# A change to a kernel

A Trainium2 kernel in Tile. Each change is traced through the code before it is run; then its result is given, and at the end why.

## The inputs

From the reference program:

~~~python
D_MODEL = 1024
BATCH = 1
SEQ = 512
DEPTH = 2
HG_HEADS = 4
HG_DIM = 64
HG_WIDTH = HG_HEADS * HG_DIM
HG_CHUNK = 64
ATT_HEADS = 4
ATT_DIM = 64
ATT_WIDTH = ATT_HEADS * ATT_DIM
IDX_HEADS = 8
IDX_DIM = 64
TOPK_MAX = 256
Q_BLOCK = 128
ROPE_THETA = 10000.0
SSM_HEADS = 8
SSM_HEADDIM = 64
SSM_WIDTH = SSM_HEADS * SSM_HEADDIM
SSM_GROUPS = 2
SSM_STATE = 128
SSM_CONV = 4
SSM_CHUNK = 128
CONV_CH = SSM_WIDTH + 2 * SSM_GROUPS * SSM_STATE
MIX_WIDTH = HG_WIDTH + ATT_WIDTH + SSM_WIDTH
IN_SPLITS = (HG_WIDTH, HG_WIDTH, HG_WIDTH, HG_WIDTH,
             ATT_WIDTH, ATT_DIM, ATT_DIM, IDX_HEADS * IDX_DIM, IDX_DIM, IDX_HEADS,
             SSM_WIDTH, CONV_CH, SSM_HEADS)
IN_WIDTH = (4 * HG_WIDTH + ATT_WIDTH + 2 * ATT_DIM + IDX_HEADS * IDX_DIM + IDX_DIM + IDX_HEADS
            + SSM_WIDTH + CONV_CH + SSM_HEADS)
D_FF = 2816
EPS = 1e-6
NEG_BIG = -1e30
kernel_name = "hybrid_hgrn2_dsa_ssd_macaron_adaln"
_drawn_inputs = setup_inputs
def setup_inputs(seed: int = 0) -> dict:
    key = jax.random.key(seed)
    ks = jax.random.split(key, 24)
    f32 = jnp.float32
    def nrm(k, shape, s):
        return jax.random.normal(k, shape, f32) * s
    x = nrm(ks[0], (BATCH, SEQ, D_MODEL), 1.0)
    c = nrm(ks[1], (BATCH, D_MODEL), 1.0)
    w_ada = nrm(ks[2], (DEPTH, D_MODEL, 9 * D_MODEL), 0.5 * D_MODEL ** -0.5)
    b_ada = nrm(ks[3], (DEPTH, 9 * D_MODEL), 0.02)
    norm_g = 1.0 + nrm(ks[4], (DEPTH, 3, D_MODEL), 0.05)
    w_ffn_gu = nrm(ks[5], (DEPTH, 2, D_MODEL, 2 * D_FF), D_MODEL ** -0.5)
    w_ffn_down = nrm(ks[6], (DEPTH, 2, D_FF, D_MODEL), D_FF ** -0.5)
    w_in = nrm(ks[7], (DEPTH, D_MODEL, IN_WIDTH), D_MODEL ** -0.5)
    w_out = nrm(ks[8], (DEPTH, MIX_WIDTH, D_MODEL), MIX_WIDTH ** -0.5)
    lb_logits = nrm(ks[9], (DEPTH, HG_WIDTH), 1.0)
    hg_norm_g = 1.0 + nrm(ks[10], (DEPTH, HG_WIDTH), 0.05)
    idx_k_norm_g = 1.0 + nrm(ks[11], (DEPTH, IDX_DIM), 0.05)
    idx_k_norm_b = nrm(ks[12], (DEPTH, IDX_DIM), 0.01)
    conv_w = nrm(ks[13], (DEPTH, SSM_CONV, CONV_CH), SSM_CONV ** -0.5)
    conv_b = nrm(ks[14], (DEPTH, CONV_CH), 0.01)
    dt0 = jnp.exp(jax.random.uniform(ks[15], (DEPTH, SSM_HEADS), f32, math.log(1e-3), math.log(1e-1)))
    dt_bias = dt0 + jnp.log(-jnp.expm1(-dt0))
    a_log = jnp.log(jax.random.uniform(ks[16], (DEPTH, SSM_HEADS), f32, 1.0, 16.0))
    d_skip = 1.0 + nrm(ks[17], (DEPTH, SSM_HEADS), 0.1)
    ssm_norm_g = 1.0 + nrm(ks[18], (DEPTH, SSM_WIDTH), 0.05)
    final_norm_g = 1.0 + nrm(ks[19], (D_MODEL,), 0.05)
    return {"x": x, "c": c, "w_ada": w_ada, "b_ada": b_ada, "norm_g": norm_g,
            "w_ffn_gu": w_ffn_gu, "w_ffn_down": w_ffn_down, "w_in": w_in, "w_out": w_out,
            "lb_logits": lb_logits, "hg_norm_g": hg_norm_g, "idx_k_norm_g": idx_k_norm_g,
            "idx_k_norm_b": idx_k_norm_b, "conv_w": conv_w, "conv_b": conv_b, "dt_bias": dt_bias,
            "a_log": a_log, "d_skip": d_skip, "ssm_norm_g": ssm_norm_g, "final_norm_g": final_norm_g}
def setup_inputs(seed=0):
    import zlib
    import numpy as np
    out = dict(_drawn_inputs(seed))
    spreads = {}
    factors = {'hg_norm_g': 7.421,
     'idx_k_norm_g': 8.0,
     'idx_k_norm_b': 8.0,
     'conv_b': 8.0,
     'd_skip': 3.173,
     'ssm_norm_g': 3.647}
    for name, (base, spread) in spreads.items():
        noise = np.random.default_rng([zlib.crc32(name.encode()), seed]).standard_normal(out[name].shape)
        drawn = base * np.exp(spread * noise) if base else spread * noise
        out[name] = __import__('jax').numpy.asarray(drawn.astype(out[name].dtype))
    for name, factor in factors.items():
        out[name] = (out[name] * factor).astype(out[name].dtype)
    return out
~~~

## The kernel

This version passes the check below. Parts that the changes do not touch are left out, as marked.

~~~python
import math
from contextlib import ExitStack
import numpy as np
import concourse.bacc as bacc
import concourse.bass as bass
import concourse.tile as tile
from concourse import mybir
from concourse.bass_utils import run_bass_kernel_spmd
F32 = mybir.dt.float32
F32R = mybir.dt.float32r
U8 = mybir.dt.uint8
AF = mybir.ActivationFunctionType
OP = mybir.AluOpType
AX = mybir.AxisListType
P = 128
D = 1024
S = 512
NF = D // P
NB = S // P
DEPTH = 2
DFF = 2816
NJ = DFF // P
EPS = 1e-6
NEG = -1e30
GONE = -3e38
TOPK = 128
IH = 8
# ... lines 28 to 37 stand in the diff
IDXLAT = 5.0
HP = 500
ORD = 'thas'
DORD = 'hiqvcCG'
HOLD = 2.5
RES = 4
EXLAT = 2.5
PTLAT = 4.5
STLAT = 10.0
DTAT = 'st'
IDXV = (1,)
LVE = 'VV'
LDG = 0
MTLAT = 12.0
KDLAT = 5.0
FP = (2,)
KT = (7, 10)
KO = (2, 3, 4, 5, 6, 7)
SLOTS = {"H": 16, "A": 14, "B": 9, "C": 18}
WBUF = 3
GF = (10, 11, 12)
NU = 18
DSPLIT = ((0, 6), (6, 11))
LEVELS = (64, 32, 16, 8, 4, 2, 1)
C_UP, C_LOW, C_NEG, C_COSF, C_SINF, C_COST, C_SINT, C_END = 0, 128, 256, 384, 896, 1408, 1536, 1664
V_BADA, V_NG, V_HGG, V_SSG, V_CW, V_CB, V_DS, V_END = 0, 72, 96, 98, 102, 134, 142, 146
R_KG, R_KB, R_DTB, R_ALOG, R_END = 0, 64, 128, 136, 144
def body(nc, tc, A):
    ctx = ExitStack()
    with ctx:
        pool = lambda name, bufs, **kw: ctx.enter_context(tc.tile_pool(name=name, bufs=bufs, **kw))
        cp = pool("consts", 1)
        wp = pool("weights", 4)
        ap = pool("acts", 1)
        sp = pool("small", 2)
        pm = pool("psmm", 2, space=bass.MemoryType.PSUM)
        pq = pool("pssm", 2, space=bass.MemoryType.PSUM)
        V, ACT, PE, GP = nc.vector, nc.scalar, nc.tensor, nc.gpsimd
        def act(tag, name, dt=F32, shape=(P, S)):
            return ap.tile(list(shape), dt, name=name, tag="act" + tag, bufs=SLOTS[tag])
        def mm(name, shape=(P, S)):
            return pm.tile(list(shape), F32, name=name, tag="mm")
        def sm(name, shape=(P, S)):
            return pq.tile(list(shape), F32, name=name, tag="sm", bufs=6)
        def pair(name):
            return [sm(name) for _ in range(2)]
        def blk(b):
            return slice(b * P, (b + 1) * P)
        with tc.high_priority(0):
            ident = cp.tile([P, P], F32, name="ident")
            nc.sync.dma_start(ident, A["ident"])
            cT = cp.tile([P, NF], F32, name="cT")
            nc.sync.dma_start(cT, A["cT"])
            vec = [cp.tile([P, V_END], F32, name=f"vec{l}") for l in range(DEPTH)]
# ... lines 92 to 100 stand in the diff
        negm = cst[:, C_NEG:C_NEG + P]
        cosF = cst[:, C_COSF:C_COSF + S]
        sinF = cst[:, C_SINF:C_SINF + S]
        cosT = cst[:, C_COST:C_COST + P].rearrange("p (b i) -> p b i", b=NB)
        sinT = cst[:, C_SINT:C_SINT + P].rearrange("p (b i) -> p b i", b=NB)
        fng = cp.tile([P, NF], F32, name="fng")
        masks = cp.tile([P, len(LEVELS), NB * 64], U8, name="masks")
        lbl = cp.tile([P, DEPTH, 2], F32, name="lbl")
        rows = [cp.tile([P, R_END], F32, name=f"rows{l}") for l in range(DEPTH)]
        def late_constants():
            nc.sync.dma_start(cst, A["cst"])
            nc.sync.dma_start(vec[1], A["vecs"][1])
            nc.sync.dma_start(fng, A["fng"])
            nc.sync.dma_start(lbl, A["lbl"])
            for l in range(DEPTH):
                nc.sync.dma_start(rows[l], A["rows"][l])
        ones = cp.tile([P, P], F32, name="ones")
        V.memset(ones, 1.0)
        mhalf = cp.tile([P, 16], F32, name="mhalf")
        V.memset(mhalf, -0.5)
        cond = cp.tile([P, NF], F32, name="cond")
        with tc.high_priority(0):
            ACT.activation(cond, cT, AF.Silu)
            crow = cp.tile([P, 2, S], F32, name="crow")
            for h in range(2):
                ps = mm("crowp")
                for k in range(4):
                    PE.transpose(ps[:, blk(k)], cond[:, 4 * h + k:4 * h + k + 1].to_broadcast([P, P]), ident)
                ACT.activation(crow[:, h], ps, AF.Copy)
        hst = [[cp.tile([P, P], F32, name=f"hst{i}{f}") for f in range(2)] for i in range(2)]
        for t in hst[0] + hst[1]:
            GP.memset(t, 0.0)
        lbs = cp.tile([P, DEPTH, 2, 2], F32, name="lbs")
# ... lines 134 to 140 stand in the diff
            V.tensor_add(t0, e0, e1)
            V.reciprocal(t0, t0)
            V.tensor_mul(e0, e0, t0)
            V.tensor_mul(e1, e1, t0)
            V.tensor_sub(lbs[:, 0, 0], e0, e0)
            V.tensor_add(t0, e0, e1)
            V.tensor_sub(lbs[:, 1, 0], t0, e0)
            for l in range(DEPTH):
                V.tensor_scalar(lbs[:, l, 1], lbs[:, l, 0], -1.0, 1.0, op0=OP.mult, op1=OP.add)
        mod = [cp.tile([P, NU, 4], F32, name=f"mod{l}") for l in range(DEPTH)]
# ... lines 151 to 189 stand in the diff
        ssq_t = {}
        def sumsq(f, h=slice(0, S), tag="C", eng=GP):
            sq = act(tag, "sq")
            ACT.activation(sq[:, h], X[f][:, h], AF.Square)
            if f == 0:
                ssq_t["t"] = sq
            else:
                (eng if f < NF - 1 else V).tensor_add(ssq_t["t"][:, h], ssq_t["t"][:, h], sq[:, h])
        def update(f, ps, gate, nxt, done, h=slice(0, S)):
            V.scalar_tensor_tensor(X[f][:, h], ps[:, h], gate, X[f][:, h], op0=OP.mult, op1=OP.add)
            if done:
                sumsq(f, h)
            if nxt:
                xsplit(*nxt, f)
        def scaled_x(f, h):
            ACT.activation(X[f][:, h], X[f][:, h], AF.Copy, scale=fng[:, f:f + 1])
        def finish(h, prb):
            rb = act("C", "rb", shape=(P, HS))
            ACT.activation(rb, prb, AF.Copy)
            for f in range(0, NF, 2):
                t = act("C", "fin", shape=(P, 2, HS))
                V.tensor_mul(t[:, 0], X[f][:, h], prb)
                if f in FP:
                    GP.tensor_mul(t[:, 1], X[f + 1][:, h], rb)
                else:
                    V.tensor_mul(t[:, 1], X[f + 1][:, h], prb)
                (nc.sync, nc.scalar)[f // 2 % 2].dma_start(A["out"][:, f:f + 2, h], t)
        def rstd(bs, tag):
            n = len(bs)
            ps = tag("msps", (P, n))
            for i, b in enumerate(bs):
                PE.matmul(ps[:, i:i + 1], ssq_t["t"][:, blk(b)], ones[:, 0:1], start=True, stop=True)
            rs = sp.tile([P, n], F32, name="rs")
            ssq_t["mean"] = V.tensor_scalar(rs, ps, 1.0 / D, EPS, op0=OP.mult, op1=OP.add).ins
            GP.tensor_tensor(rs, rs, mhalf[:, :n], op=OP.pow)
            return rs
        def spread_rows(rs, tag):
            n = rs.shape[-1]
            rb = tag("rsb", (P, n * P))
            for i in range(n):
                PE.transpose(rb[:, blk(i)], rs[:, i:i + 1].to_broadcast([P, P]), ident)
            return rb
        def first_tiles():
            hh = [act("H", "hhi", F32R) for f in range(NF)]
            hl = [act("H", "hlo", F32R) for f in range(NF)]
            return hh, hl
        ahead = []
        def xsplit(l, i, f):
            hi, lo = act("H", "xhi", F32R), act("H", "xlo", F32R)
            g = gsc[l][:, i, f:f + 1]
            ACT.activation(hi, X[f], AF.Copy, scale=g)
            V.scalar_tensor_tensor(lo, X[f], g, hi.bitcast(F32), op0=OP.mult, op1=OP.subtract)
            ahead.append((hi, lo))
        def lead(l, i, ws, ps):
            ts = []
            if LDG:
                with tc.high_priority(WAHEAD):
                    for wh, wl, raw in ws:
                        r4 = raw.rearrange("p (a b m) -> p a b m", a=4, b=2)
                        GP.tensor_tensor(r4, r4,
                                         mod[l][:, i * 6:i * 6 + 4, 1::2][:, :, :, None].to_broadcast([P, 4, 2, P]),
                                         op=OP.mult)
                        r = act("A", "shw", shape=(P, P))
                        V.tensor_reduce(r, raw.rearrange("p (q m) -> p m q", q=NF), axis=AX.X, op=OP.add)
                        ts.append(r)
            else:
                with tc.high_priority(WAHEAD):
                    for wh, wl, raw in ws:
                        t = act("A", "shw", shape=(P, P))
                        V.tensor_scalar(t, raw[:, blk(0)], shift_of(l, i, 0), None, op0=OP.mult)
                        for q in range(1, NF):
                            V.scalar_tensor_tensor(t, raw[:, blk(q)], shift_of(l, i, q), t, op0=OP.mult, op1=OP.add)
                        ts.append(t)
            pb = sm("pb", (P, 2))
            with tc.manual_schedule(engines={mybir.EngineType.PE}):
                for k, (xh, xl) in enumerate(ahead):
                    if k == KR[0]:
                        rs = rstd(range(NB), sm)
                    if k == KR[1]:
                        rb = act("C", "rb")
                        ACT.activation(rb, spread_rows(rs, sm), AF.Copy)
                    for (wh, wl, _), p in zip(ws, ps):
                        mm3(p, wh[:, blk(k)], wl[:, blk(k)], xh, xl, k == 0, k == NF - 1)
            for c, t in enumerate(ts):
                PE.matmul(pb[:, c:c + 1], t, ones[:, 0:1], start=True, stop=True)
            ahead.clear()
            sb = sp.tile([P, 2], F32, name="sb")
            V.tensor_copy(sb, pb)
            hh, hl, tt = [], [], []
            with tc.manual_schedule(engines={mybir.EngineType.DVE}):
                for f in range(NF + 1):
                    if f < NF:
                        hi, t = act("H", "hhi", F32R), act("C", "ht")
                        V.scalar_tensor_tensor(t, X[f], gsc[l][:, i, f:f + 1], rb, op0=OP.mult, op1=OP.mult)
                        ACT.activation(hi, t, AF.Identity, bias=shift_of(l, i, f))
                        hh.append(hi)
                        tt.append(t)
                    if f:
                        lo = act("H", "hlo", F32R)
                        V.scalar_tensor_tensor(lo, tt[f - 1], shift_of(l, i, f - 1), hh[f - 1].bitcast(F32),
                                               op0=OP.add, op1=OP.subtract)
                        hl.append(lo)
            return hh, hl, sb, rb
        def weights(src, n, keep=False, eng=None):
            with tc.high_priority(max(0, min(WAHEAD, tc.cur_priority - floor[0]))):
                raw = wp.tile([P, n], F32, name="wraw", tag="wraw")
                nc.sync.dma_start(raw, src)
                hi = wp.tile([P, n], F32R, name="whi", tag="whi", bufs=WBUF)
                lo = wp.tile([P, n], F32R, name="wlo", tag="wlo", bufs=WBUF)
                ACT.activation(hi, raw, AF.Copy)
                (eng or V).tensor_sub(lo, raw, hi.bitcast(F32))
            return (hi, lo, raw) if keep else (hi, lo)
        clk = [0.0]
        def tick(us):
            clk[0] += us
        def weave(dense, chains):
            when = lambda e: e[0]() if callable(e[0]) else e[0]
            src, todo = [0.0, dense], [[0.0, g] for g in chains]
            while src or todo:
                live = todo + ([src] if src else [])
                e = next((e for e in live if when(e) <= clk[0]), None)
                if e is None:
                    e = min(live, key=when)
                    assert when(e) < math.inf
                    clk[0] = when(e)
                r = next(e[1], e)
                if r is not e:
                    e[0] = r if callable(r) else clk[0] + (r or 0.0)
                elif e is src:
                    src = None
                else:
                    todo.remove(e)
        def mm3(ps, wh, wl, xh, xl, first, last):
            tick(0.681)
            PE.matmul(ps, wh, xh, start=first, stop=False)
            PE.matmul(ps, wh, xl, start=False, stop=False)
# ... lines 326 to 398 stand in the diff
                        pg, pu = mm("pg"), sm("pu")
                        with tc.issue_after(floor[1]):
                            wg, wu = [weights(A["wgu"][l, w, j, g], 1024) for g in range(2)]
                        for (wh, wl), ps in ((wg, pg), (wu, pu)):
# ... lines 403 to 414 stand in the diff
                    hi = act("A", "ahi", F32R)
                    if jj % 2 == 0:
                        lo2 = act("B", "alo", F32R, (P, 2, S))
# ... lines 418 to 426 stand in the diff
                for f in range(NF):
                    pd = mm("pd")
                    ws = [weights(A["wdn"][l, w, hf, f, :, j0 * P:j1 * P], (j1 - j0) * P) for j0, j1 in DSPLIT]
                    def down(h, j0, j1):
                        for j in range(j0, j1):
                            g = j >= DSPLIT[1][0]
                            wh, wl = ws[g]
                            c = blk(j - DSPLIT[g][0])
                            mm3(pd[:, h], wh[:, c], wl[:, c], ah[j][:, h], al[j][:, h], j == 0, j == n - 1)
                    gate = gate_of(l, i, f)
                    if hf == 0 or nxt or f < NF - 1:
                        down(slice(0, S), 0, n)
                        update(f, pd, gate, nxt if hf else None, hf)
                        if hf and nxt is None:
                            scaled_x(f, slice(0, S))
                    else:
                        with tc.manual_schedule(engines={mybir.EngineType.PE}):
                            down(half(0), 0, n)
                            update(f, pd, gate, None, hf, half(0))
                            scaled_x(f, half(0))
                            pd = mm("pd")
                            down(half(1), 0, KT[0])
                            rs = rstd((0, 1), sm)
                            down(half(1), KT[0], KT[1])
                            prb = spread_rows(rs, sm)
                            down(half(1), KT[1], n)
                            update(f, pd, gate, None, hf, half(1))
                            rs = rstd((2, 3), sm)
                            scaled_x(f, half(1))
                            with tc.issue_after(ssq_t["mean"]):
                                finish(half(0), prb)
                            finish(half(1), spread_rows(rs, sm))
                    next(side, None)
# ... lines 460 to 463 left out
        def mixer(l, nxt):
            iqp = pair("pq")
            hh, hl, sb, rb = lead(l, 1, [weights(A["winF"][l, 2 + c], 1024, True) for c in range(2)], iqp)
            with tc.manual_schedule(engines={mybir.EngineType.PE}):
                mixer_woven(l, nxt, iqp, hh, hl, sb, rb)
        def mixer_woven(l, nxt, iqp, hh, hl, sb, rb):
            vc, rw = vec[l], rows[l]
            at = {}
# ... lines 472 to 474 left out
            def mark(k, lat):
                at[k] = clk[0] + lat
            def need(*ks):
                return lambda: max(at.get(k, math.inf) for k in ks)
# ... lines 479 to 482 left out
            def fm(c):
                wh, wl = weights(A["winF"][l, c], 1024, eng=GP if c in GF else None)
                ps = mm("pf")
                for k in range(NF):
                    mm3(ps, wh[:, blk(k)], wl[:, blk(k)], hh[k], hl[k], k == 0, k == NF - 1)
                    yield
                return ps
            def tm_group(name, n, kc, evac):
                ws = [weights(A[name][l, q], kc * n) for q in range(NF // kc)]
                for bp in range(2):
                    pp = mm("pt", (P, 2, n))
                    for kk in range(NF):
                        wh, wl = ws[kk // kc]
                        k = kk % kc
                        wk = slice(k * n, (k + 1) * n)
                        for u in range(2):
                            b = 2 * bp + u
                            o = pp[:, u]
                            first = kk == 0 and u == 0
                            last = kk == NF - 1 and u == 1
                            g = dict(skip_group_check=True)
                            PE.matmul(o, hh[kk][:, blk(b)], wh[:, wk], start=first, stop=False, **g)
                            PE.matmul(o, hl[kk][:, blk(b)], wh[:, wk], start=False, stop=False, **g)
                            PE.matmul(o, hh[kk][:, blk(b)], wl[:, wk], start=False, stop=last, **g)
# ... lines 507 to 509 left out
            def rope_fm(ps, c=None, tag="A"):
                raw = act(tag, "rraw")
                if c is None:
                    ACT.activation(raw, ps, AF.Copy)
                else:
                    tc.keep_in_program_order(V.tensor_mul(raw, ps, rb))
                    ACT.activation(raw, raw, AF.Identity, bias=sb[:, c:c + 1])
                o = act(tag, "rope")
                for q in range(4):
                    d = q ^ 1
                    nc.scalar.dma_start(o[32 * q:32 * q + 32], raw[32 * d:32 * d + 32])
                V.tensor_tensor(o, o, sinF, op=OP.mult)
                GP.tensor_tensor(raw, raw, cosF, op=OP.mult)
                V.tensor_add(o, o, raw)
                return o
            kv = sp.tile([P, NB, 208], F32, name="kv", bufs=1)
            ak, av, ik, iw, dtr = (kv[:, :, c0:c1] for c0, c1 in ((0, 64), (64, 128), (128, 192), (192, 200), (200, 208)))
            iqr, aqr, kr_ = [], [], []
            def keys():
                V.tensor_scalar(iw, iw, IH ** -0.5 * 64 ** -0.5, None, op0=OP.mult)
                mean = sp.tile([P, NB], F32, name="lnm")
                V.tensor_reduce(mean, ik, axis=AX.X, op=OP.add)
                V.tensor_scalar(mean, mean, 1.0 / 64, None, op0=OP.mult)
                V.tensor_tensor(ik, ik, bc(mean, NB, 64), op=OP.subtract)
                lsq = act("A", "lsq", shape=(P, NB, 64))
                ACT.activation(lsq, ik, AF.Square)
                var = sp.tile([P, NB], F32, name="lnv")
                V.tensor_reduce(var, lsq, axis=AX.X, op=OP.add)
                V.tensor_scalar(var, var, 1.0 / 64, EPS, op0=OP.mult, op1=OP.add)
                GP.tensor_tensor(var, var, mhalf[:, :NB], op=OP.pow)
                V.tensor_tensor(ik, ik, bc(var, NB, 64), op=OP.mult)
                V.tensor_tensor(ik, ik, rw[:, None, R_KG:R_KG + 64].to_broadcast([P, NB, 64]), op=OP.mult)
                V.tensor_tensor(ik, ik, rw[:, None, R_KB:R_KB + 64].to_broadcast([P, NB, 64]), op=OP.add)
                t1 = sp.tile([P, NB, 32], F32, name="rt1")
                for src in (ik, ak):
                    kr = act("A", "kr", shape=(P, NB, 2, 64))
                    x1, x2 = src[:, :, 0:32], src[:, :, 32:64]
                    o1, o2 = kr[:, :, 0, 0:32], kr[:, :, 0, 32:64]
                    V.tensor_tensor(t1, x2, sinT, op=OP.mult)
                    V.tensor_tensor(o1, x1, cosT, op=OP.mult)
                    V.tensor_tensor(o1, o1, t1, op=OP.subtract)
                    V.tensor_tensor(t1, x1, sinT, op=OP.mult)
                    V.tensor_tensor(o2, x2, cosT, op=OP.mult)
                    V.tensor_tensor(o2, o2, t1, op=OP.add)
                    ACT.activation(kr[:, :, 1], kr[:, :, 0], AF.Copy)
                    kr_.append(kr)
# ... lines 556 to 560 left out
            def d_forget():
                kf.append(act("B", "kf", shape=(P, 2, S)))
                lf.append(act("B", "lf", shape=(P, 2, S)))
                for f in range(2):
# ... lines 565 to 567 left out
                    ACT.activation(k_, ps, AF.Sigmoid, scale=-1.0)
                    ub = lbs[:, l, 1, f:f + 1]
                    V.tensor_scalar(l_, l_, ub, lbs[:, l, 0, f:f + 1], op0=OP.mult, op1=OP.add)
# ... lines 571 to 600 left out
            def d_conv():
                for f in range(NF):
                    ps = yield from fm(10 + f)
                    raw, t = act("C", "xraw"), act("C", "xbc")
# ... lines 605 to 637 left out
            def topk():
# ... lines 639 to 652 left out
                last = [0.0]
# ... lines 654 to 683 left out
            def select():
                for j in range(1, NB):
# ... lines 686 to 689 left out
                    for r in range(TOPK // 8):
                        first = V.max(m8, acc[:, :n])
# ... lines 692 to 709 left out
            def hgrn():
# ... lines 711 to 743 left out
                ready = clk[0] + 6.0
                for li, m in enumerate(LEVELS):
                    xl = cur
# ... lines 747 to 762 left out
                    ready = nready
# ... lines 764 to 786 left out
                last = clk[0] + KDLAT
                for b in range(NB):
                    yield need_pair(last)
                    last = clk[0] + STLAT
# ... lines 791 to 825 left out
                    sq = sp.tile([P, 4, 64], F32, name="hsq")
# ... lines 827 to 834 left out
            def attends():
# ... lines 836 to 838 left out
                for j in range(NB):
# ... lines 840 to 842 left out
                    bias = negm if j == 0 else selb[j][:, :n]
# ... lines 844 to 899 left out
            def ssd():
# ... lines 901 to 942 left out
                def decays(b):
# ... lines 944 to 974 left out
                    for g in range(2):
                        mt = mts[:, g]
                        for r in range(4):
# ... lines 978 to 981 left out
                            else:
                                ACT.activation(mt[:, r], pr[g][:, blk(r)], AF.Relu, scale=-1.0,
                                               bias=acs[:, b, h:h + 1])
# ... lines 985 to 987 left out
                def outputs(b, prev, xdt, bt, mts, ready):
# ... lines 989 to 1018 left out
                    for g in range(2):
                        sq = sp.tile([P, 256], F32, name="ssq", bufs=1)
# ... lines 1021 to 1053 left out
            def ysplit(f0, tag):
# ... lines 1055 to 1060 left out
                for f in (f0, f0 + 1):
                    ps = pp[f - f0]
                    if tag == "B":
                        t = act("B", "yhl", F32R, (P, 2, S))
                        hi, lo = t[:, 0], t[:, 1]
                    else:
                        hi, lo = act(tag, "yhi", F32R), act(tag, "ylo", F32R)
# ... lines 1068 to 1076 left out
            def halves(name):
# ... lines 1078 to 1083 left out
            def project(ks, tile, load, nxt, last):
                for f in range(NF):
                    if not last and f == RES:
                        yield need("tail")
                    wh, wl, off = load(f)
# ... lines 1089 to 1115 left out
        spread = lambda us: [v for u in us for v in (0, u)]
# ... lines 1117 to 1152 left out
def lay_out(x, c, w_ada, b_ada, norm_g, w_ffn_gu, w_ffn_down, w_in, w_out, lb_logits, hg_norm_g,
            idx_k_norm_g, idx_k_norm_b, conv_w, conv_b, dt_bias, a_log, d_skip, ssm_norm_g, final_norm_g):
    C = np.ascontiguousarray
    fm = lambda v: v.reshape(-1, P).T
    I = {}
# ... lines 1158 to 1167 left out
    vecs, rows = [], []
# ... lines 1169 to 1182 left out
    hq, hf, hi, hg, aq, ak, av, iq, ik, iw, sz, sxbc, sdt = np.split(
# ... lines 1184 to 1202 left out
def build(I):
    nc = bacc.Bacc("TRN2", target_bir_lowering=False, num_devices=1,
                   dynamic_dma_scratch_size=2048)
    A = {k: nc.dram_tensor(k, v.shape, mybir.dt.from_np(v.dtype), kind="ExternalInput").ap() for k, v in I.items()}
    A["out"] = nc.dram_tensor("out", (P, NF, S), F32, kind="ExternalOutput").ap()
# ... lines 1208 to 1213 left out
    I = lay_out(**{k: np.asarray(v) for k, v in inputs.items()})
# ... lines 1215 to 1218 left out
~~~

## The check

Each version is built for the chip and then run in the instruction-level simulator with its race detector on. The run must end, and the outputs must be finite and agree with the reference within bounds. A version can fail by a data race, a semaphore race, a deadlock, NaN or inf, wrong values, a read of memory that it has not written, or a refusal by the build. The simulator fills memory that was never written with NaN and refuses most reads of bytes that still belong to an earlier tile. Tile gives a tile its slot at its first write; tiles of one tag take their slots in the order in which the code first writes them, while other ready work may be reordered; a deadlock over slots is found when the kernel is built.

## Change 1, to the kernel above

~~~diff
--- before.py
+++ after.py
@@ -28,10 +28,16 @@
 AH = 4
 SH = 8
 WAHEAD = 3000
-SEQ = "xwxwxwxxxxx"
-WE = (1, 0, 0, 1)
+EV = "s0 x0 w0 w1 s1 x1 w2 s2 x2 w3 s3 x3 w4 s4 x4 x5 s5 x6 x7 s6 s7 h0 w5 h1 w6 h2 w7 h3 h4 h5 h6 h7"
+BYTES = {"s": 0.52, "h": 0.52, "x": 0.26, "w": 0.52}
+RATE = 0.39
+DMA0 = 4.6
 KR = (4, 5)
 NA = 8
+AW = "BwwBwwB"
+RT = (2.0, 4.0)
+SQL = 1.5
+MANUAL = ("PE", "DVE", "Activation", "SP")
 SPACE = 1.6
 LEVLAT = 6.0
 ATTLAT = 6.5
@@ -92,9 +98,7 @@
             nc.sync.dma_start(vec[0], A["vecs"][0])
             X = []
             for f in range(NF):
-                t = cp.tile([P, S], F32, name=f"x{f}")
-                nc.sync.dma_start(t, A["xT"][:, f, :])
-                X.append(t)
+                X.append(cp.tile([P, S], F32, name=f"x{f}"))
         cst = cp.tile([P, C_END], F32, name="cst")
         upm = cst[:, C_UP:C_UP + P]
         lowm = cst[:, C_LOW:C_LOW + P]
@@ -134,7 +138,7 @@
         def lower_bounds():
             w = cp.tile([P, 4, 2], F32, name="lbw")
             e0, e1, t0 = w[:, 0], w[:, 1], w[:, 2]
-            V.tensor_tensor(t0, lbl[:, 0], lbl[:, 1], op=OP.max)
+            tc.keep_in_program_order(V.tensor_tensor(t0, lbl[:, 0], lbl[:, 1], op=OP.max))
             V.tensor_tensor(e0, lbl[:, 0], t0, op=OP.subtract)
             V.tensor_tensor(e1, lbl[:, 1], t0, op=OP.subtract)
             ACT.activation(w[:, 0:2], w[:, 0:2], AF.Exp)
@@ -151,39 +155,29 @@
         gsc = [cp.tile([P, 3, NF], F32, name=f"gsc{l}") for l in range(DEPTH)]
         gate_of = lambda l, i, f: mod[l][:, i * 6 + 4 + f // 4, f % 4:f % 4 + 1]
         shift_of = lambda l, i, f: mod[l][:, i * 6 + f // 2, 2 * (f % 2) + 1:2 * (f % 2) + 2]
-        def ada(l, u, first=False):
+        def ada(l, u):
             part = sp.tile([P, 4, 2], F32, name="adap", bufs=3)
             for q in range(8):
                 c, h = divmod(q, 2)
                 raw = act("C", "adaw")
-                dma = nc.sync.dma_start(raw, A["wada"][l, u, q]).ins
-                if first:
-                    floor[1] = dma
+                nc.sync.dma_start(raw, A["wada"][l, u, q])
                 V.scalar_tensor_tensor(raw, raw, 1.0, crow[:, h], op0=OP.mult, op1=OP.mult,
                                        accum_out=part[:, c, h:h + 1])
-                if first and q % 4 == 3:
-                    ada_fin(l, u, part, (c - 1, c + 1))
-                    yield
-            if not first:
-                ada_fin(l, u, part, (0, 4))
-        def ada_fin(l, u, part, cs):
-            c0, c1 = cs
-            m = mod[l][:, u, c0:c1]
-            V.tensor_add(m, part[:, c0:c1, 0], part[:, c0:c1, 1])
-            V.tensor_add(m, m, vec[l][:, V_BADA + 4 * u + c0:V_BADA + 4 * u + c1])
+            m = mod[l][:, u, :]
+            V.tensor_add(m, part[:, :, 0], part[:, :, 1])
+            V.tensor_add(m, m, vec[l][:, V_BADA + 4 * u:V_BADA + 4 * u + 4])
             i, r = divmod(u, 6)
             if r < 4:
-                f0, f1 = 2 * r + c0 // 2, 2 * r + c1 // 2
+                f0, f1 = 2 * r, 2 * r + 2
                 o = V_NG + i * NF
-                V.scalar_tensor_tensor(gsc[l][:, i, f0:f1], mod[l][:, u, c0:c1:2], 1.0,
+                V.scalar_tensor_tensor(gsc[l][:, i, f0:f1], mod[l][:, u, 0:4:2], 1.0,
                                        vec[l][:, o + f0:o + f1], op0=OP.add, op1=OP.mult)
             elif i != 1:
                 V.tensor_scalar(m, m, 0.5, None, op0=OP.mult)
         def ada_side(items):
             for it in items:
                 if it:
-                    for _ in ada(*it):
-                        pass
+                    ada(*it)
                 yield
         HS = S // 2
         half = lambda th: slice(th * HS, (th + 1) * HS)
@@ -326,73 +320,228 @@
             PE.matmul(ps, wl, xh, start=False, stop=last)
         floor = [0, None]
         def begin(pre):
-            with tc.high_priority(0):
-                for f in range(NF):
-                    sumsq(f, tag="A", eng=V)
-                rs = rstd(range(NB), mm)
-                rb = act("A", "rb")
-                ACT.activation(rb, spread_rows(rs, mm), AF.Copy)
-                hh, hl = first_tiles()
-                W = {}
-                def product(k, j):
+            first = {}
+            with tc.high_priority(0), tc.manual_schedule(engines=set(getattr(mybir.EngineType, e) for e in MANUAL)):
+                part = cp.tile([P, NF, 2], F32, name="part0")
+                b1 = cp.tile([P, 4, 2], F32, name="bada1")
+                V.tensor_scalar(b1, vec[0][:, V_BADA:V_BADA + 16].rearrange("p (u c) -> p u c", u=4)[:, :, 0::2],
+                                1.0, None, op0=OP.add)
+                tiles = [(0, 0), (0, 1), (1, 0), (1, 1), (2, 0), (2, 1), (3, 0), (3, 1)]
+                NL = 5
+                bank = [sm("pgu") for _ in range(6)]
+                bank += [None, None]
+                ss = mm("ssq")
+                W, XK, HK, raws, here, g_ok = {}, {}, {}, {}, set(), set()
+                av, todo, pend, cnt = {}, [], [], [0] * 8
+                t = dict(dve=5.0, dma=DMA0, pe=7.0)
+                nada = [0]
+                def dve(us, at=0.0):
+                    t["dve"] = max(t["dve"], at) + us
+                    return t["dve"]
+                def flush(keep=()):
+                    for f in pend[:]:
+                        pend.remove(f)
+                        f()
+                def product(n, k):
+                    if bank[n] is None:
+                        bank[n] = mm("pgu")
+                    wh, wl = W[n]
+                    xh, xl = (XK if n < NL else HK)[k]
                     b = blk(k % 4)
-                    for (wh, wl), ps in zip(W[j], pre[j]):
-                        mm3(ps, wh[k // 4][:, b], wl[k // 4][:, b], hh[k], hl[k], k == 0, k == NF - 1)
-                units = [ada(0, u, True) for u in range(4)]
-                k = 0
-                for step in SEQ:
-                    if step == "x":
-                        next(units[k // 2], None)
-                        t = act("A", "ht")
-                        GP.tensor_mul(t, X[k], rb)
-                        g = dict(scale=gsc[0][:, 0, k:k + 1], bias=shift_of(0, 0, k))
-                        ACT.activation(hh[k], t, AF.Identity, **g)
-                        ACT.activation(t, t, AF.Identity, **g)
-                        V.tensor_sub(hl[k], t, hh[k].bitcast(F32))
-                        for j in W:
-                            product(k, j)
-                        k += 1
+                    mm3(bank[n], wh[k // 4][:, b], wl[k // 4][:, b], xh, xl, cnt[n] == 0, cnt[n] == NF - 1)
+                    cnt[n] += 1
+                def pump(until):
+                    while todo and t["pe"] < until:
+                        c = [e for e in todo if e[0] <= until and (rbv or e[1] != 1)]
+                        if not c:
+                            break
+                        e = min(c, key=lambda e: e[1:3])
+                        todo.remove(e)
+                        t["pe"] = max(t["pe"], e[0]) + e[3]
+                        e[4]()
+                def ready(n, k):
+                    if n in W and k in (XK if n < NL else HK):
+                        at = max(av[("w", n)], av[("x" if n < NL else "h", k)]) + 0.15
+                        todo.append((at, 2 if n < NL else 1, (k, n), 0.681, lambda: product(n, k)))
+                def got_w(n):
+                    for k in range(NF):
+                        ready(n, k)
+                def got_x(k):
+                    for n in range(NL):
+                        ready(n, k)
+                def got_h(k):
+                    for n in range(NL, 8):
+                        ready(n, k)
+                def square(k):
+                    sq = act("A", "sq")
+                    ACT.activation(sq, X[k], AF.Square)
+                    def go():
+                        PE.matmul(ss, ones, sq, start=k == 0, stop=k == NF - 1)
+                        if k == NF - 1:
+                            root()
+                    todo.append((t["dma"] + SQL, 0, (k, 0), 0.87, go))
+                rbv = []
+                def root():
+                    rows_ = act("A", "rows")
+                    ACT.activation(rows_, ss, AF.Copy)
+                    def turn():
+                        ms = mm("msps")
+                        for b in range(NB):
+                            PE.transpose(ms[:, blk(b)], rows_[:, blk(b)], ident)
+                        rs = sp.tile([P, NB], F32, name="rs")
+                        V.tensor_scalar(rs, ms[:, 0::P], 1.0 / D, EPS, op0=OP.mult, op1=OP.add)
+                        GP.tensor_tensor(rs, rs, mhalf[:, :NB], op=OP.pow)
+                        def spread():
+                            rb = act("C", "rb")
+                            ACT.activation(rb, spread_rows(rs, mm), AF.Copy)
+                            rbv.append(rb)
+                        todo.append((t["pe"] + RT[1], 0, (9, 0), 0.44, spread))
+                    todo.append((t["pe"] + RT[0], 0, (8, 0), 0.44, turn))
+                def split_x(k):
+                    tag = "H" if k < 6 else "C"
+                    hi, lo = act(tag, "xhi", F32R), act(tag, "xlo", F32R)
+                    g = gsc[0][:, 0, k:k + 1]
+                    ACT.activation(hi, X[k], AF.Copy, scale=g)
+                    def low():
+                        V.scalar_tensor_tensor(lo, X[k], g, hi.bitcast(F32), op0=OP.mult, op1=OP.subtract)
+                        av[("x", k)] = dve(0.745)
+                        XK[k] = (hi, lo)
+                        got_x(k)
+                    pend.append(low)
+                def ada_chunk(k, h):
+                    n = nada[0]
+                    nada[0] += 1
+                    if AW[n % len(AW)] == "w":
+                        raw = wp.tile([P, 1024], F32, name="adaw", tag="wraw")
                     else:
-                        j = len(W)
-                        if j < 2:
-                            pre[j] = mm("pg"), sm("pu")
-                        else:
-                            t = pair("pgu")
-                            pre[j] = tuple(t)
-                        W[j] = [first_weights(A["wgu"][0, 0, j, g], WE[j], j > 1) for g in range(2)]
-                        for q in range(k):
-                            product(q, j)
+                        raw = act("B", "adaw", F32, (P, 2, S)).rearrange("p q s -> p (q s)")
+                    c = 2 * (k % 2) + h
+                    floor[1] = nc.sync.dma_start(raw.rearrange("p (q s) -> p q s", q=2),
+                                                 A["wada"][0, k // 2, 2 * c:2 * c + 2].rearrange("q p s -> p q s")).ins
+                    V.scalar_tensor_tensor(raw, raw, 1.0, crow.rearrange("p q s -> p (q s)"), op0=OP.mult, op1=OP.mult,
+                                           accum_out=part[:, k, h:h + 1])
+                    dve(1.22, t["dma"])
+                def weight(n):
+                    j, g = tiles[n]
+                    src = A["wgu"][0, 0, j, g]
+                    if n < NL:
+                        raw = [act("C", "fraw") for _ in range(2)]
+                        for q in range(2):
+                            nc.sync.dma_start(raw[q], src[:, q * S:(q + 1) * S])
+                        raws[n] = raw
+                    else:
+                        r = wp.tile([P, 1024], F32, name="wraw", tag="wraw")
+                        nc.sync.dma_start(r, src)
+                        raw = [r[:, :S], r[:, S:]]
+                    if n <= NL:
+                        hi = [act("A", "fw", F32R) for _ in range(2)]
+                        l2 = act("B", "fw", F32R, (P, 2, S))
+                        lo = [l2[:, 0], l2[:, 1]]
+                    else:
+                        a = wp.tile([P, 1024], F32R, name="whi", tag="whi", bufs=WBUF)
+                        b = wp.tile([P, 1024], F32R, name="wlo", tag="wlo", bufs=WBUF)
+                        hi, lo = [[v[:, :S], v[:, S:]] for v in (a, b)]
+                    for q in range(2):
+                        ACT.activation(hi[q], raw[q], AF.Copy)
+                    def low():
+                        for q in range(2):
+                            V.tensor_sub(lo[q], raw[q], hi[q].bitcast(F32))
+                        W[n] = (hi, lo)
+                        av[("w", n)] = dve(1.4)
+                        got_w(n)
+                    pend.append(low)
+                def shift_x(n):
+                    ht = act("C", "ht")
+                    V.scalar_tensor_tensor(ht, X[n], gsc[0][:, 0, n:n + 1], rbv[0], op0=OP.mult, op1=OP.mult)
+                    dve(0.745)
+                    flush()
+                    hi, lo = act("H", "hhi", F32R), act("H", "hlo", F32R)
+                    ACT.activation(hi, ht, AF.Identity, bias=shift_of(0, 0, n))
+                    hh.append(hi)
+                    hl.append(lo)
+                    def low():
+                        V.scalar_tensor_tensor(lo, ht, shift_of(0, 0, n), hi.bitcast(F32), op0=OP.add, op1=OP.subtract)
+                        av[("h", n)] = dve(0.745)
+                        HK[n] = (hi, lo)
+                        got_h(n)
+                    pend.append(low)
+                hh, hl, wait_h = [], [], []
+                for e in EV.split():
+                    kind, n = e[0], int(e[1])
+                    t["dma"] += BYTES[kind] / RATE
+                    if kind == "x":
+                        nc.sync.dma_start(X[n], A["xT"][:, n, :])
+                        square(n)
+                        flush()
+                    elif kind == "w":
+                        weight(n)
+                        last = pend.pop()
+                        flush()
+                        pend.append(last)
+                    elif kind == "s":
+                        ada_chunk(n, 0)
+                        V.scalar_tensor_tensor(gsc[0][:, 0, n:n + 1], part[:, n, 0:1], b1[:, n // 2, n % 2:n % 2 + 1],
+                                               vec[0][:, V_NG + n:V_NG + n + 1], op0=OP.add, op1=OP.mult)
+                        dve(0.15)
+                        flush()
+                        g_ok.add(n)
+                    else:
+                        ada_chunk(n, 1)
+                        o = V_BADA + 4 * (n // 2) + 2 * (n % 2) + 1
+                        V.tensor_add(shift_of(0, 0, n), part[:, n, 1:2], vec[0][:, o:o + 1])
+                        dve(0.15)
+                        flush()
+                        wait_h.append(n)
+                    while rbv and wait_h:
+                        shift_x(wait_h.pop(0))
+                    if kind == "x":
+                        here.add(n)
+                    if kind in "xs" and n in g_ok and n in here:
+                        split_x(n)
+                    pump(t["dve"])
+                while wait_h:
+                    pump(t["dve"] + 0.5) if rbv else pump(t["pe"] + 1.0)
+                    if rbv:
+                        shift_x(wait_h.pop(0))
+                flush()
+                pump(1e9)
+            for n, (j, g) in enumerate(tiles):
+                pre.setdefault(j, []).append(bank[n])
+                if n < NL:
+                    first.setdefault(j, []).append(raws[n])
             floor[0] = tc.cur_priority
-            return hh, hl
-        def first_weights(src, eng, big):
-            raw = wp.tile([P, 1024], F32, name="wraw", tag="wraw")
-            nc.sync.dma_start(raw, src)
-            hi, lo = [], []
-            if big:
-                h = wp.tile([P, 1024], F32R, name="whi", tag="whi", bufs=WBUF)
-                t = wp.tile([P, 1024], F32R, name="wlo", tag="wlo", bufs=WBUF)
-                hi, lo = [[v[:, :512], v[:, 512:]] for v in (h, t)]
-            else:
-                t = act("B", "fw", F32R, (P, 2, S))
-                hi, lo = [act("A", "fw", F32R) for _ in range(2)], [t[:, 0], t[:, 1]]
-            for q in range(2):
-                c = slice(q * 512, (q + 1) * 512)
-                ACT.activation(hi[q], raw[:, c], AF.Copy)
-                (V if eng else GP).tensor_sub(lo[q], raw[:, c], hi[q].bitcast(F32))
-            return hi, lo
+            return hh, hl, rbv[0], first
+        def shifts(l, i, halves):
+            ts = []
+            for raw in halves:
+                t = act("A", "shw", shape=(P, P))
+                V.tensor_scalar(t, raw[0][:, blk(0)], shift_of(l, i, 0), None, op0=OP.mult)
+                for q in range(1, NF):
+                    V.scalar_tensor_tensor(t, raw[q // 4][:, blk(q % 4)], shift_of(l, i, q), t, op0=OP.mult, op1=OP.add)
+                ts.append(t)
+            pb = mm("pb", (P, 2))
+            for c, t in enumerate(ts):
+                PE.matmul(pb[:, c:c + 1], t, ones[:, 0:1], start=True, stop=True)
+            sb = sp.tile([P, 2], F32, name="sb")
+            V.tensor_copy(sb[:, :len(ts)], pb[:, :len(ts)])
+            return sb
         def ffn(l, w, side, nxt):
             i = 2 * w
             n = NJ // 2
             pre = {}
+            seq = [list(range(n)), list(range(n, 2 * n))]
             if l == 0 and i == 0:
-                hh, hl = begin(pre)
+                hh, hl, rb, first = begin(pre)
+                seq[0] = [3, 0, 4, 1, 5, 2, 6, 7, 8, 9, 10]
             else:
+                first = {}
                 pre[0] = mm("pg"), sm("pu")
                 hh, hl, sb, rb = lead(l, i, [weights(A["wgu"][l, w, 0, g], 1024, True) for g in range(2)], pre[0])
             for hf in range(2):
-                ah, al = [], []
-                for jj in range(n):
-                    j = hf * n + jj
+                ah, al = {}, {}
+                for jj, j in enumerate(seq[hf]):
+                    if j in first:
+                        sb = shifts(l, i, first[j])
                     if j in pre:
                         pg, pu = pre[j]
                     else:
@@ -403,12 +552,15 @@
                             for k in range(NF):
                                 mm3(ps, wh[:, blk(k)], wl[:, blk(k)], hh[k], hl[k], k == 0, k == NF - 1)
                     a = act("C", "a")
-                    if j == 0 and (l or i):
-                        u = act("C", "u")
+                    if j in first or j == 0:
                         V.tensor_mul(a, pg, rb)
-                        V.tensor_mul(u, pu, rb)
                         ACT.activation(a, a, AF.Silu, bias=sb[:, 0:1])
-                        V.scalar_tensor_tensor(a, u, sb[:, 1:2], a, op0=OP.add, op1=OP.mult)
+                        if j in first and len(first[j]) == 1:
+                            V.tensor_mul(a, a, pu)
+                        else:
+                            u = act("C", "u")
+                            V.tensor_mul(u, pu, rb)
+                            V.scalar_tensor_tensor(a, u, sb[:, 1:2], a, op0=OP.add, op1=OP.mult)
                     else:
                         ACT.activation(a, pg, AF.Silu)
                         V.tensor_mul(a, a, pu)
@@ -418,9 +570,9 @@
                     lo = lo2[:, jj % 2]
                     ACT.activation(hi, a, AF.Copy)
                     V.tensor_sub(lo, a, hi.bitcast(F32))
-                    ah.append(hi)
-                    al.append(lo)
-                    if l == 0 and i == 0 and j == 0:
+                    ah[j - hf * n] = hi
+                    al[j - hf * n] = lo
+                    if l == 0 and i == 0 and j == 5:
                         with tc.issue_after(floor[1]):
                             late_constants()
                     next(side, None)
~~~

### Trace

1. The hunks, in order.
- Constants: `SEQ` and `WE` go. `EV`, `BYTES`, `RATE`, `DMA0`, `AW`, `RT`, `SQL` and `MANUAL` come.
- `X` tiles lose their early load, which moves into `begin`.
- `lower_bounds` gains an order pin.
- `ada` loses its `first` form. Units 0..3 of layer 0 are now formed in `begin`.
- `begin` is rewritten. It uses PSUM tags `sm` (6) and `mm` (2), SBUF tags A 14, B 9, C 18, H 16, and `wraw` 4, `whi`/`wlo` 3. PE, DVE, Activation and SP follow program order.
- `shifts` is new: tag A, one `mm` bank, `sb`.
- `ffn` gets the order `[3, 0, 4, 1, 5, 2, 6, ...]`, dictionaries `ah`/`al`, and a shift path for `j in first`.
- `late_constants` moves to j == 5.

2. Are the new modulation columns right? `c = 2 * (k % 2) + h` reads `wada` rows 2c and 2c+1, the two halves that the old `divmod(q, 2)` gave. Scale is `(part + b1) * vec[V_NG + n]`, with `b1` = bias + 1 at column 4(n//2)+2(n%2). Shift adds bias column 4(n//2)+2(n%2)+1 and writes `shift_of(0, 0, n)`. The even columns of `mod[0]` units 0..3 stay unwritten, and their printed reader is the `LDG` branch, with `LDG = 0`. Values agree.

3. Is the norm root right? `PE.matmul(ss, ones, sq, ...)` over k = 0..7 gives the same row on all partitions. Four transposes put token b*128+p on partition p of block b, and `ms[:, 0::P]` reads one column of each block. `ss` and `ms` use both `mm` slots; the `rsb` tile reuses `ss` after `rows_` was copied. `bank[6]` and `bank[7]` are taken lazily, after `rb`. Job j = 3 is first in `seq[0]` and empties both before `shifts` asks for `pb`. Closed for PSUM.

4. Tags A, B, C. By w4, A holds 10 `fw` slots, leaving 4 for `sq`; w5 takes two more after the squares are summed. B has six `fw` and three for `adaw`. C has 10 `fraw`, 4 for x6 and x7, 1 `rb`, and 3 left for `ht`, whose reader is flushed one shift later. No cycle appears there.

5. Tag H. `tag = "H" if k < 6 else "C"` gives 2 × 6 = 12 tiles for x0..x5. `shift_x` adds `hhi` and `hlo` for n = 0..7, 16 tiles, kept for the later jobs of `ffn`. That is 28 tiles on 16 slots: h0 and h1 take the four free ones, and the last 12 need all twelve x tiles released. So h7 needs a release of x5, which needs products (k=5, n=0..4) finished. Question: in PE program order, do those products stand before the products that read h7?

6. The order is fixed by `pump`: `c = [e for e in todo if e[0] <= until and (rbv or e[1] != 1)]`, then `min(c, key=lambda e: e[1:3])`. Sums have rank 0, h products rank 1, x products rank 2, lowest k first. The clocks are ordinary Python, so the order can be computed. Each s, w or h adds 1.333 to `dma`, each x 0.667; an ada chunk with its small op is 1.37 on `dve`, a weight low 1.4, an x low or `ht` 0.745.

7. First trips. s0: dve 7.303. x0: sum ready at 8.1. w0: x0 low, dve 8.048. w1: w0 low, 9.448; the sum runs, pe 8.97. s1: dve 13.37, product (0,0) runs, pe 10.279. Here pairs are (k,n). x1, w2: dve 14.115, (0,1) runs, pe 14.318. s2: dve 16.885, (1,0),(1,1), pe 15.68. x2, w3: sum, then (0,2), pe 17.716. s3: dve 20.4; (1,2),(2,0),(2,1),(2,2), pe 20.44. x3, w4: sum, pe 21.31. s4: dve 23.915; (0,3),(1,3),(2,3),(3,0), pe 24.034.

8. Middle. x4, x5: dve 24.66, one sum, pe 24.904. s5: dve 26.03, sum, (0,4), pe 26.455. x6: dve 26.775, sum, pe 27.325. x7: none. s6: dve 28.145, last sum, pe 28.195, `turn` due at 30.195. s7: dve 30.26; `turn` has rank 0 and is taken, pe 30.635, `spread` due at 32.635. h0: dve 32.375; (1,4),(2,4),(3,1), pe 32.678. w5: none. h1: dve 35.145; `spread`, so `rbv` is set, then (3,2),(3,3),(3,4), pe 35.161.

9. w6: `shift_x(0)` and `shift_x(1)` run with the lows of w5 already done and w6 flushed; dve 38.78. No h product is ready until 38.93, so (4,0)..(4,4) and (5,0) run, pe 39.247. h2: dve 41.64; (0,5),(0,6),(1,5),(1,6) win by rank, pe 41.97. w7: dve 42.385; the h2 products are due 42.535, so (5,1) runs, pe 42.65. Left of x5: n = 2, 3, 4.

10. From here rank 1 always has an entry. h3: dve 45.9, (0,7) due 45.305, pe 45.986. h4: dve 48.76; (1,7),(2,5),(2,6),(2,7),(3,5), pe 49.391. h5: dve 51.62; (3,6),(3,7),(4,5), pe 51.706. h6: dve 54.48; (4,6),(4,7),(5,5), pe 54.566. h7: dve 57.34; (5,6),(5,7),(6,5), pe 57.426. Then `flush()` emits the h7 low, and `pump(1e9)` takes (6,6),(6,7),(7,5),(7,6),(7,7), and only then x products (5,2),(5,3),(5,4).

11. Does anything break the tie? h2..h6 reuse x0..x4, whose products were all emitted by w6. For h7, `act("H", "hhi", F32R)` is first written by an ACT activation waiting for an x5 slot. That slot is held until (5,2)..(5,4), which stand on PE behind (7,5). (7,5) reads h7. `MANUAL` names "PE", so that order is kept; the Trainium skill's TensorE page likewise has matmuls start and complete in program order. The h0..h6 tiles cannot yield a slot, since jobs 4..10 read `hh[k]` and `hl[k]` afterwards. The cycle is closed: h7 → x5 release → (5,2) → (7,5) → h7.

12. Remaining places. `shifts` reads `raw[q // 4]` from the kept `fraw` halves, written by DMA. For j = 2 one half is used, and `pu` with h inputs is multiplied without a shift, consistently. `ah[j - hf * n]` covers 0..10 under the new order.

13. Weighing: the slot cycle on tag H depends only on build-time arithmetic, with three products on the wrong side, so it holds on every schedule and comes before any value is compared. The forecast is a deadlock over slots found at the build.

Verdict before the run: it deadlocks (chance of passing: 6 in 100).

### Result

The version deadlocked.

~~~text
DeadlockException: Deadlock detected!
Tile whi_683 (needed by I-685, InstActivation from kernel.py::293) is waiting for a slot of tag 'whi' (without tag= or offset=, a tile's tag is its name) of pool 'weights' (bufs=3); all of that tag's slots are held by whi_379, whi_433, whi_677.
Tile hhi_507 (needed by I-509, InstActivation from kernel.py::459) is waiting for a slot of tag 'actH' of pool 'acts' (bufs=16); all of that tag's slots are held by hhi_387, hhi_393, hhi_418, hhi_449, hhi_463, hhi_488, hlo_388, hlo_394, hlo_419, hlo_450, hlo_464, hlo_489, xhi_287, xhi_299, xlo_288, xlo_300.
Tile wraw_933 (needed by I-934, InstDMACopy from kernel.py::290) is waiting for a slot of tag 'wraw' (without tag= or offset=, a tile's tag is its name) of pool 'weights' (bufs=4); all of that tag's slots are held by wraw_681, wraw_804, wraw_810, wraw_927.
If the tiles on a line above must be live at the same time, raise bufs= for their tag or give some of them another tag.
  line 1367, in kernel: nc = build(I)
  line 1360, in build: with tile.TileContext(nc, schedule_with_timeline_sim=True) as tc:
~~~

## Trying a fix

Steps 5 and 11 found this cycle, one tile late. Step 8 adds 2.0 instead of `RT[1]` = 4.0, so `spread` falls due at 34.635. Thus (4,4) trails (6,5): `hhi_507` is h6, needing x4 (`xhi_287`, `xlo_288`). The remedy: x products with k < 6 outrank h products.

~~~diff
--- before.py
+++ after.py
@@ -363,5 +363,6 @@
                     if n in W and k in (XK if n < NL else HK):
                         at = max(av[("w", n)], av[("x" if n < NL else "h", k)]) + 0.15
-                        todo.append((at, 2 if n < NL else 1, (k, n), 0.681, lambda: product(n, k)))
+                        rank = 1 if n >= NL else 0.5 if k < 6 else 2
+                        todo.append((at, rank, (k, n), 0.681, lambda: product(n, k)))
                 def got_w(n):
                     for k in range(NF):
~~~

Rank 0.5 passes the `rbv` filter and beats rank 1. By w6, (4,2) is emitted; h2 then takes (4,3), (4,4), (5,0), (5,1), w7 takes (5,2), and h3 takes (5,3), (5,4). All precede the shifts of h6 and h7, so all twelve x slots can be released. x6 and x7 stay in tag C with room for `ht`. The whi and wraw waits should follow H. A second fault in the later jobs or left-out lines remains the main risk. Chance of passing: 76 in 100.

The patched version passed the check.

The run confirms that the deadlock is gone and that nothing behind it fails; the patched version was not run on a chip. The patch cures the fault. It gives up the priority of h products over ready x products with k < 6. It still rests on the order of `EV`: the lows of x5 and w4 are emitted before any h low, so each x product with k < 6 is due before any h product, whatever `RT` is. An `EV` that moved `s5` or `w4` behind the shifts could bring the cycle back. More slots in `SLOTS["H"]` would be another place, but only with space freed elsewhere in SBUF. Besides (4,4), product (4,3) also trailed (6,5).

## Why change 1 failed

On an engine kept in program order, every reader of a tile whose slot is to be reused has to stand before the first reader of the tile that takes it. `pump` ranked by readiness and kind and knew nothing of slots. Before the change no x products existed in `begin`: only the h pairs sat in tag H there, 16 tiles on 16 slots, and none needed a release.

On a chip. The build stops while the instructions are being ordered, so no program exists and nothing reaches a chip.

The trace in hindsight. The forecast was right. Steps 5, 6 and 11 decided it: right cycle, wrong pair.

Step 2, "their printed reader is the `LDG` branch": that branch reads `1::2`, the odd columns. The printed reader of even columns is the `gsc` line of `ada`, which `begin` replaces for those units.

Step 8, "`spread` due at 32.635": `RT[1]` is 4.0, so 34.635. Its "(3,2),(3,3),(3,4), pe 35.161" is (3,2) alone, pe 35.756.

Step 9, "(4,0)..(4,4) and (5,0) run, pe 39.247": (3,3), (3,4), (4,0), (4,1), (4,2) run, pe 39.161. At h2 three run, pe 41.726; at w7 (1,6), not "(5,1)", pe 42.407. "Left of x5: n = 2, 3, 4" omits (5,0), (5,1), (4,3) and (4,4).

Step 10's "(5,2),(5,3),(5,4)" should begin with (4,3).

Step 11, "whose products were all emitted by w6": x4's were not, so h6 blocks first.

Step 13, "three products on the wrong side": there are seven, (4,3), (4,4) and (5,0)..(5,4).

To carry over. Where a build-time model orders instructions on an engine kept in program order, and old and new tiles share a tag, check for each new tile that the last readers of the tile whose slot it needs are emitted before the first reader of the new one.
